# A change to a kernel

A Trainium2 kernel in raw Bass. Each change is traced through the code before it is run; then its result is given, and at the end why.

## The inputs

From the reference program:

~~~python
D_MODEL = 1024
BATCH = 1
SEQ = 512
DEPTH = 2
CHUNK = 64
Q_BLOCK = 128
N_BUCKETS = 32
MAX_DISTANCE = 128
EPS = 1e-6
A_HEADS = D_MODEL // 256
A_QK_DIM = 64
A_V_DIM = 2 * A_QK_DIM
A_WIDTH = A_HEADS * A_V_DIM
CONV_CH = D_MODEL // 2
CONV_WIDTH = 31
EVEN_IN = 3 * A_WIDTH + 2 * CONV_CH
GLA_HEADS = 4
GLA_KEY = D_MODEL // 2
GLA_VAL = D_MODEL
GLA_DK = GLA_KEY // GLA_HEADS
GLA_DV = GLA_VAL // GLA_HEADS
GATE_RANK = 16
GATE_TAU = 16.0
ODD_IN = 2 * GLA_KEY + 2 * GLA_VAL + GATE_RANK
PEER_HEADS = 8
N_KEYS = 128
N_EXPERTS = N_KEYS * N_KEYS
PEER_TOPK = 16
PEER_KEY_DIM = 256
PEER_HALF = PEER_KEY_DIM // 2
TOKEN_BLOCK = 128
kernel_name = "hybrid_diffattn_conformer_gla_peer"
_drawn_inputs = setup_inputs
def setup_inputs(seed: int = 0) -> dict:
    key = jax.random.key(seed)
    ks = iter(jax.random.split(key, 32))
    f32 = jnp.float32
    n_even = (DEPTH + 1) // 2
    n_odd = DEPTH // 2
    def nrm(shape, scale):
        return jax.random.normal(next(ks), shape, f32) * scale
    def gain(shape):
        return 1.0 + nrm(shape, 0.02)
    return {
        "x": nrm((BATCH, SEQ, D_MODEL), 1.0),
        "rel_bias": nrm((N_BUCKETS, A_HEADS), 0.1),
        "ln_mix": gain((DEPTH, D_MODEL)),
        "ln_ffn": gain((DEPTH, D_MODEL)),
        "even_w_in": nrm((n_even, D_MODEL, EVEN_IN), D_MODEL ** -0.5),
        "lam_q1": nrm((n_even, A_QK_DIM), 0.1),
        "lam_k1": nrm((n_even, A_QK_DIM), 0.1),
        "lam_q2": nrm((n_even, A_QK_DIM), 0.1),
        "lam_k2": nrm((n_even, A_QK_DIM), 0.1),
        "subln_g": gain((n_even, A_V_DIM)),
        "conv_w": nrm((n_even, CONV_WIDTH, CONV_CH), CONV_WIDTH ** -0.5),
        "conv_b": nrm((n_even, CONV_CH), 0.02),
        "conv_ln_g": gain((n_even, CONV_CH)),
        "conv_ln_b": nrm((n_even, CONV_CH), 0.02),
        "even_w_out": nrm((n_even, A_WIDTH + CONV_CH, D_MODEL), (A_WIDTH + CONV_CH) ** -0.5),
        "odd_w_in": nrm((n_odd, D_MODEL, ODD_IN), D_MODEL ** -0.5),
        "w_gate2": nrm((n_odd, GATE_RANK, GLA_KEY), GATE_RANK ** -0.5),
        "b_gate2": nrm((n_odd, GLA_KEY), 0.1),
        "gla_norm_g": gain((n_odd, GLA_DV)),
        "odd_w_out": nrm((n_odd, GLA_VAL, D_MODEL), GLA_VAL ** -0.5),
        "peer_w_query": nrm((DEPTH, D_MODEL, PEER_HEADS * PEER_KEY_DIM), D_MODEL ** -0.5),
        "peer_sub_keys": nrm((DEPTH, PEER_HEADS, 2, N_KEYS, PEER_HALF), PEER_HALF ** -0.5),
        "peer_u": nrm((DEPTH, N_EXPERTS, D_MODEL), D_MODEL ** -0.5),
        "peer_v": nrm((DEPTH, N_EXPERTS, D_MODEL), 0.25),
        "ln_final": gain((D_MODEL,)),
    }
def setup_inputs(seed=0):
    import zlib
    import numpy as np
    out = dict(_drawn_inputs(seed))
    spreads = {}
    factors = {'lam_q1': 63.302,
     'conv_ln_g': 2.825,
     'conv_ln_b': 3.035,
     'gla_norm_g': 14.551,
     'ln_final': 8.117,
     'ln_ffn': 3.034,
     'subln_g': 2.951}
    for name, (base, spread) in spreads.items():
        noise = np.random.default_rng([zlib.crc32(name.encode()), seed]).standard_normal(out[name].shape)
        drawn = base * np.exp(spread * noise) if base else spread * noise
        out[name] = __import__('jax').numpy.asarray(drawn.astype(out[name].dtype))
    for name, factor in factors.items():
        out[name] = (out[name] * factor).astype(out[name].dtype)
    return out
~~~

## The kernel

This version passes the check below. Parts that the changes do not touch are left out, as marked.

~~~python
import math
from contextlib import ExitStack
import numpy as np
import concourse.bass as bass
from concourse import mybir
F32 = mybir.dt.float32
BF16 = mybir.dt.bfloat16
U32 = mybir.dt.uint32
ALU = mybir.AluOpType
ACT = mybir.ActivationFunctionType
AX = mybir.AxisListType.X
P = 128
D = 1024
T = 512
KD = D // P
TT = T // P
EPS = 1e-6
HEADS = 4
DV = 128
QK = 64
CT = 4
TAPS = 31
LAM_INIT = 0.8 - 0.6 * math.exp(0.0)
NEG = -1e30
CHUNK = 64
# ... lines 26 to 32 stand in the diff
REL = 640
TPG = 4
NG = NK // TPG
# ... lines 36 to 38 left out
GT = 1
TD = T - GT * P
DT = TT - GT
# ... lines 42 to 50 left out
C_GAIN = 0
# ... lines 52 to 54 left out
C_LNG = C_CONVB + CT
C_LNB = C_LNG + CT
C_GLAG = C_LNB + CT
C_LAM = C_GLAG + 2
NCOL = C_LAM + 4
K_ID = 0
# ... lines 61 to 65 left out
A_RAW = 0
# ... lines 67 to 75 left out
def build(nc, x_d, cols_d, const_d, hot_d, relb_d, wmix_d, wz_d, wg2_d, wq_d, u_d, ur0_d, ur1_d, v0_d, v1_d,
# ... lines 77 to 82 left out
    with ExitStack() as ctx:
# ... lines 84 to 88 left out
        xnT = sb("xnT", [P, KD, T])
        xnh = sb("xnh", [P, KD, TD], BF16)
        xnl = sb("xnl", [P, KD, TD], BF16)
        cols = sb("cols", [P, NCOL])
        const = sb("const", [P, NCONST])
        iota_2 = sb("iota_2", [P, P, 2], BF16)
        zeros = sb("zeros", [P, T], BF16)
        epsc = sb("epsc", [P, 1])
# ... lines 97 to 101 left out
        std = sb("std", [P, TT])
        rstd = sb("rstd", [P, TT])
# ... lines 104 to 111 left out
        hss = sb("hss", [P, 16])
        hstd = sb("hstd", [P, 16])
        hrstd = sb("hrstd", [P, 16])
        dcy = sb("dcy", [P, HEADS, NCH])
        arena = sb("arena", [P, ARENA])
        ps = ctx.enter_context(nc.psum_tensor("ps", [P, 8, 512], F32))
# ... lines 118 to 129 left out
        ident = const[:, K_ID:K_ID + P]
# ... lines 131 to 134 left out
        wblk = [view(A_RAW + 4096 * s, KD, 512) for s in range(2)]
# ... lines 136 to 162 left out
        g_qT = view(8192, HEADS, T)
        g_k = view(10240, TT, 512)
        g_v = view(12288, TT, D)
        g_g = view(16384, TT, D)
        g_nla = view(20480, TT, 512)
        g_dec = view(22528, TT, 512)
        g_st = view(24576, NCH, HEADS, DVG)
        g_rl = view(24576, TT, 512)
        g_ab = view(26624, TT, 512)
        g_oT = view(32768, KD, T)
        g_z = view(36864, T)
        g_w2 = view(37376, T)
# ... lines 175 to 211 left out
        f_g = view(0, D)
        f_y = view(4096, TT, D)
        consts_in = sem("consts_in")
        x_in = [sem(f"x_in{tt}") for tt in range(TT)]
        lnf_in = sem("lnf_in")
        wg2_in = sem("wg2_in")
# ... lines 218 to 221 left out
        w_in = [sem(f"w_in{s}") for s in range(2)]
# ... lines 223 to 225 left out
        pool_prep = sem("pool_prep")
        norm_std = sem("norm_std")
        xs_ready = sem("xs_ready")
        xt_done = sem("xt_done")
        xt_low = sem("xt_low")
        xt_high = sem("xt_high")
        xn_split = sem("xn_split")
        p_done = sem("p_done")
        p_free = sem("p_free")
        o_done = sem("o_done")
        o_free = sem("o_free")
        tr_done = sem("tr_done")
        tr_free = sem("tr_free")
# ... lines 239 to 258 left out
        hstd_ready = sem("hstd_ready")
        heads_ready = sem("heads_ready")
        lg_abs = sem("lg_abs")
        nla_ready = sem("nla_ready")
        kdec_ready = sem("kdec_ready")
        kv_done = sem("kv_done")
        st_ready = sem("st_ready")
# ... lines 266 to 300 left out
        out_done = sem("out_done")
        block = ctx.enter_context(nc.Block())
        NB0, NB1 = 7, 9
# ... lines 304 to 316 stand in the diff
                sp.dma_start(x[:, tt], x_d[tt * P:(tt + 1) * P]).then_inc(x_in[tt], 16)
            x_load(0)
            sp.dma_start(const[:], const_d).then_inc(consts_in, 16)
            sp.dma_start(cols[:], cols_d).then_inc(consts_in, 16)
# ... lines 321 to 323 left out
            x_load(2)
            x_load(3)
            def block_load(b):
# ... lines 327 to 333 stand in the diff
            def peer_loads(L):
                T0, G0 = STREAM * L, 2 * NG * L
                def head_load(h):
                    sp.wait_ge(s_done, h + (PH * L + 1))
                    sp.dma_start(qk_w, wq_d[L, h]).then_inc(wq_in, 16)
                if L == 0:
                    sp.wait_ge(p_done, U0)
                else:
                    sp.wait_ge(kdec_ready, TT)
# ... lines 343 to 348 left out
                def stream_load(src, g, s):
                    sp.wait_ge(hi_ready, T0 + TPG * (g - 1))
                    sp.wait_ge(lo_ready, T0 + TPG * (g - 1))
                    sp.dma_start(rawf[s], src).then_inc(raw_in[s], 16)
# ... lines 353 to 381 left out
            skewed = bass.AP(skew_d.tensor, P - 1, [[REL - 1, P], [P * REL, HEADS], [1, T]])
# ... lines 383 to 386 left out
            sp.wait_ge(hi_ready, STREAM)
            sp.wait_ge(lo_ready, STREAM)
            block_load(NB0)
# ... lines 390 to 396 stand in the diff
            sp.wait_ge(hi_ready, 2 * STREAM)
            sp.wait_ge(lo_ready, 2 * STREAM)
            sp.dma_start(f_g, lnf_d).then_inc(lnf_in, 16)
            for tt in range(TT):
                sp.wait_ge(xs_ready, 4 * TT + tt + 1)
                sp.dma_start(out_d[tt * P:(tt + 1) * P], f_y[:, tt]).then_inc(y_out, 16)
            sp.wait_ge(y_out, 16 * TT)
        @block.gpsimd
        def _(pool):
            pool.memset(m_up[:, :, 0:TAPS - 1], 0.0).then_inc(pool_prep, 1)
# ... lines 407 to 412 left out
                at = bass.IndirectOffsetOnAxis(ap=eidx[:, g % P:g % P + 1], axis=0)
                pool.indirect_dma_start(ring[n % NBUF], None, ur_d[L] if g < P else vr_d[L], at).then_inc(gat_in[n % NBUF], 16)
            for g in range(2 * P):
# ... lines 416 to 422 stand in the diff
        def _(act):
            act.sem_inc(g_read, 2)
# ... lines 425 to 431 left out
            def norm_tile(k, tt):
                if k == 0:
                    act.wait_ge(x_in[tt], 16)
                else:
                    act.wait_ge(x_new, TT * (k - 1) + tt + 1)
                act.activation((m_xs if k == 0 else xs)[:, tt], x[:, tt], ACT.Square, accum_out=ss[:, tt:tt + 1])
                act.drain()
                act.activation(std[:, tt:tt + 1], ss[:, tt:tt + 1], ACT.Sqrt, bias=epsc[:], scale=1.0 / D).then_inc(norm_std, 1)
            def norm_low(k, tt):
                act.wait_ge(xt_done, 2 * (TT * k + tt) + 1)
                for kd in range(KD // 2):
                    last = act.activation(xnT[:, kd, tt * P:(tt + 1) * P], ps[:, turn_bank(k, tt), kd * P:(kd + 1) * P], ACT.Copy,
                                          scale=cols[:, C_GAIN + KD * k + kd:C_GAIN + KD * k + kd + 1])
                last.then_inc(xt_low, 1)
# ... lines 446 to 451 left out
            unit = [0]
            def unit_out(dst, func=ACT.Copy, scale=1.0, rows=P):
                j = unit[0]
                unit[0] += 1
                act.wait_ge(p_done, j + 1)
                act.activation(dst, ps[0:rows, j % 2], func, scale=scale).then_inc(p_free, 1)
            def mixer0():
# ... lines 459 to 476 left out
                def exps(u):
                    act.wait_ge(nm_ready, u + 1)
                    n = P * (u // HEADS + 1)
                    for s in range(2):
                        act.activation(m_e[u % 3][:, s, 0:n], m_e[u % 3][:, s, 0:n], ACT.Exp, scale=-1.0,
                                       bias=nmax[:, u, s:s + 1], accum_out=esum[:, u, s:s + 1]).then_inc(e_ready, 1)
                def evac(u):
# ... lines 484 to 487 left out
                    act.activation(m_pT[:, u % 2, 0:n], ps[:, 6, 0:n], ACT.Copy).then_inc(pt_out, 1)
# ... lines 489 to 494 left out
                def heads_root(at):
                    act.drain()
                    act.activation(hstd[:, at], hss[:, at], ACT.Sqrt, bias=epsc[:], scale=1.0 / DV).then_inc(hstd_ready, 1)
                exps(0)
                for u in range(16):
# ... lines 500 to 504 left out
                    if u == 3:
                        j = unit[0]
                        unit[0] += 1
                        act.wait_ge(p_done, j + 1)
                        act.activation(m_std, ps[:, j % 2], ACT.Sqrt, bias=epsc[:], scale=1.0 / (CT * P)).then_inc(cstd_ready, 1)
                        act.drain().then_inc(p_free, 1)
                    if u == 4:
                        unit_out(m_v[:, 1])
                    if u == 6:
                        for ct in range(CT):
                            act.wait_ge(cn_ready, ct + 1)
                            act.activation(m_cat[:, CT + ct], m_y[:, ct], ACT.Silu, bias=cols[:, C_LNB + ct:C_LNB + ct + 1],
                                           scale=cols[:, C_LNG + ct:C_LNG + ct + 1]).then_inc(conv_out, 1)
# ... lines 518 to 530 left out
                heads_root(slice(12, 16))
                for tt in range(TT):
                    act.wait_ge(tr_done, tt + 1)
                    act.activation(m_cat[:, 0:HEADS, tt * P:(tt + 1) * P], ps[:, 2 + tt].rearrange("p (h t) -> p h t", h=HEADS),
# ... lines 535 to 541 stand in the diff
                    act.wait_ge(p_done, j + 1)
                    act.activation(g_rl[:, tt], ps[:, j % 2], ACT.Relu, scale=-1.0)
                    act.activation(g_ab[:, tt], ps[:, j % 2], ACT.Abs).then_inc(p_free, 1)
                act.drain()
# ... lines 546 to 552 stand in the diff
                j = unit[0]
                unit[0] += 1
                act.wait_ge(p_done, j + 1)
                act.activation(dcy[:].rearrange("p h c -> p (h c)"), ps[:, j % 2, 0:HEADS * NCH], ACT.Exp,
                               scale=-1.0 / TAU).then_inc(p_free, 1)
                for tt in range(TT):
                    unit_out(g_k[:, tt])
# ... lines 560 to 575 stand in the diff
                if first is not None:
                    act.wait_ge(raw_in[s // TPG], first)
                act.wait_ge(tile_used, n + 1)
                act.activation(hi[:, s], raw[s // TPG][:, s % TPG], ACT.Copy).then_inc(hi_ready, 1)
            def peer(L):
# ... lines 581 to 604 left out
                def queries_out(h):
                    act.wait_ge(q_done, h + (PH * L + 1))
                    act.activation(qT.rearrange("p a b -> p (a b)"), ps[:, 2:4].rearrange("p a b -> p (a b)"),
                                   ACT.Copy).then_inc(q_out, 1)
                def scores_out(h):
                    act.wait_ge(s_done, h + (PH * L + 2))
                    act.wait_ge(topk_done, h + (PH * L + 1))
                    act.activation(sc.rearrange("p a s n -> p (a s n)"), ps[:, 4:6].rearrange("p a b -> p (a b)"),
                                   ACT.Copy).then_inc(s_out, 1)
                def gates_out(b):
# ... lines 615 to 618 left out
                    act.activation(gst[c % 2].rearrange("p g (q t) -> p (g q) t", q=TPG)[:, :, (b % 4) * BT:(b % 4 + 1) * BT],
                                   ps[:, at:at + 2].rearrange("p a (t n) -> p n (a t)", t=4),
                                   ACT.Copy).then_inc(g_read, 1)
# ... lines 622 to 664 left out
        def _(dve):
# ... lines 666 to 675 left out
            def norm_tile(k, tt):
                dve.wait_ge(norm_std, TT * k + tt + 1)
                dve.reciprocal(rstd[:, tt:tt + 1], std[:, tt:tt + 1])
                dve.drain()
                dve.tensor_scalar((m_xs if k == 0 else xs)[:, tt], x[:, tt], rstd[:, tt:tt + 1], None, ALU.mult).then_inc(xs_ready, 1)
            def norm_high(k, tt):
                dve.wait_ge(xt_done, 2 * (TT * k + tt) + 2)
                for kd in range(KD // 2, KD):
                    at = (kd - KD // 2) * P
                    last = dve.tensor_scalar(xnT[:, kd, tt * P:(tt + 1) * P], ps[:, turn_bank(k, tt) + 1, at:at + P],
                                             cols[:, C_GAIN + KD * k + kd:C_GAIN + KD * k + kd + 1], None, ALU.mult)
                last.then_inc(xt_high, 1)
            def norm_split(k, tt):
                norm_high(k, tt)
                if tt >= GT:
                    dve.wait_ge(xt_low, TT * k + tt + 1)
                    src, at = xnT[:, :, tt * P:(tt + 1) * P], slice((tt - GT) * P, (tt - GT + 1) * P)
# ... lines 693 to 697 left out
            def project_out(m):
                for tt in range(TT):
                    for dh in range(2):
                        j = outs[0]
                        outs[0] += 1
                        dve.wait_ge(o_done, j + 1)
                        xp = x[:, tt, dh * 512:(dh + 1) * 512]
                        dve.tensor_tensor(xp, xp, ps[:, j % 2], ALU.add).then_inc(o_free, 1)
                        if tt and dh == 0:
                            norm_split(2 * m + 1, tt - 1)
                    dve.drain().then_inc(x_new, 1)
                    norm_tile(2 * m + 1, tt)
            def mixer0():
# ... lines 711 to 755 left out
                def combine(u):
# ... lines 757 to 763 left out
                    dve.scalar_tensor_tensor(e1, e2, ratio[:, u:u + 1], e1, ALU.mult, ALU.add).then_inc(p_ready, 1)
                def values_out(u):
                    dve.wait_ge(ao_done, u + 1)
                    dve.tensor_scalar(m_ao[:, u // HEADS, (u % HEADS) * DV:(u % HEADS + 1) * DV], ps[:, 7, 0:DV],
                                      einv[:, u, 0:1], None, ALU.mult).then_inc(ao_out, 1)
                def scale_heads(tt):
                    for h in range(HEADS):
                        u = HEADS * tt + h
                        a = m_ao[:, tt, h * DV:(h + 1) * DV]
                        dve.tensor_scalar(a, a, hrstd[:, u:u + 1], None, ALU.mult).then_inc(heads_ready, 1)
                logits(0)
                logits(1)
                for u in range(16):
                    combine(u)
                    if u == 0:
                        dve.wait_ge(st_done, 1)
                        for ct in range(CT):
                            dve.scalar_tensor_tensor(m_y[:, ct], ps[:, 7], -1.0 / (CT * P), m_y[:, ct],
                                                     ALU.mult, ALU.add).then_inc(yc_ready, 1)
# ... lines 783 to 792 left out
                    if u == 5:
                        for ct in range(CT):
                            dve.tensor_tensor(m_y[:, ct], m_y[:, ct], m_rs, ALU.mult).then_inc(cn_ready, 1)
                values_out(14)
                dve.wait_ge(hstd_ready, 1)
# ... lines 798 to 801 left out
                scale_heads(1)
                scale_heads(2)
                dve.wait_ge(hstd_ready, 2)
                dve.reciprocal(hrstd[:, 12:16], hstd[:, 12:16])
                dve.drain()
                scale_heads(3)
                project_out(0)
            def mixer1():
                dve.wait_ge(lg_abs, 1)
                dve.tensor_tensor(g_nla, g_rl, g_ab, ALU.add).then_inc(nla_ready, 1)
# ... lines 812 to 846 stand in the diff
            def split_lo(n, s, first):
                if first is not None:
                    dve.wait_ge(raw_in[s // TPG], first)
                dve.wait_ge(hi_ready, n + 1)
                dve.tensor_tensor(lo[:, s], raw[s // TPG][:, s % TPG], hi[:, s], ALU.subtract).then_inc(lo_ready, 1)
            def peer(L):
# ... lines 853 to 877 left out
                def sums(count):
                    for _ in range(count):
                        if taken[0] < 2 * P:
                            row, g = taken_in()
                            dve.scalar_tensor_tensor(x[:, 0], row, cf[:, g:g + 1], x[:, 0], ALU.mult, ALU.add).then_inc(gat_free, 1)
# ... lines 883 to 988 left out
                def hots(b):
# ... lines 990 to 996 left out
                    dve.tensor_tensor(hot[1], hot[1], along(2, b), ALU.mult).then_inc(oh_ready, 1)
                def scale(k):
# ... lines 999 to 1030 left out
                for k in range(NG):
# ... lines 1032 to 1043 left out
                    else:
                        if k == HG_GROUP:
                            assert taken[0] == P
                            dve.wait_ge(hg_act, L + 1)
                            dve.tensor_tensor(cf, hg, gt[:, 0], ALU.mult)
                            dve.drain()
# ... lines 1050 to 1077 stand in the diff
            peer(1)
        @block.tensor
        def _(pe):
# ... lines 1081 to 1083 left out
            unit = [0]
            outs = [0]
            def turned(k, tt):
                if k == 0 and tt == 3:
                    pe.wait_ge(xt_low, TT * k + 1)
                    pe.wait_ge(xt_high, TT * k + 1)
                if k % 2 and tt >= 2:
                    pe.wait_ge(xt_low, TT * k + tt - 1)
                    pe.wait_ge(xt_high, TT * k + tt - 1)
                pe.wait_ge(xs_ready, TT * k + tt + 1)
                for kd in range(KD):
                    at = kd % (KD // 2) * P
                    last = pe.transpose(ps[:, turn_bank(k, tt) + kd // (KD // 2), at:at + P],
                                        (m_xs if k == 0 else xs)[:, tt, kd * P:(kd + 1) * P], ident)
                    if kd % (KD // 2) == KD // 2 - 1:
                        last.then_inc(xt_done, 1)
            def all_turned(k):
                pe.wait_ge(xt_low, TT * (k + 1))
                pe.wait_ge(xt_high, TT * (k + 1))
            def arrived(b):
                pe.wait_ge(w_in[b % 2], 16 * (b // 2 + 1))
            def unit_bank():
                j = unit[0]
                unit[0] += 1
                if j >= 2:
                    pe.wait_ge(p_free, j - 1)
                return ps[:, j % 2]
            def by_columns(b, c, cols_of=P):
                arrived(b)
                bank = unit_bank()
                at = slice(c * P, c * P + cols_of)
                for kd in range(KD):
                    last = pe.matmul(bank[0:cols_of], wblk[b % 2][:, kd, at], xnT[:, kd], start=kd == 0, stop=kd == KD - 1)
                last.then_inc(p_done, 1)
            def by_tokens(b, tt):
                arrived(b)
                bank = unit_bank()
                at = slice(tt * P, (tt + 1) * P)
# ... lines 1122 to 1128 stand in the diff
                    for dh in range(2):
                        b = b0 + dh
                        j = outs[0]
                        outs[0] += 1
                        if j >= 2:
                            pe.wait_ge(o_free, j - 1)
                        at = slice(tt * P, (tt + 1) * P)
                        for n, (kd, done, count) in enumerate(order):
                            if tt == 0 and n < begun:
                                continue
                            if dh == 0 and count[tt]:
                                pe.wait_ge(done, count[tt])
                            last = pe.matmul(ps[:, j % 2], src[:, kd, at], wblk[b % 2][:, kd], start=n == 0, stop=n == KD - 1)
# ... lines 1142 to 1150 stand in the diff
                pe.matmul(ps[:, 1, 256:258], ones[0:QK], lamp[:], start=True, stop=True).then_inc(setup_mm, 1)
                pe.wait_ge(hot_in, 16)
                pe.matmul(ps[:, 0], relb8[:].rearrange("p h j -> p (h j)"), m_hot[0:32, 0:512], start=True, stop=True)
                pe.matmul(ps[:, 1, 0:REL - 512], relb8[:].rearrange("p h j -> p (h j)"), m_hot[0:32, 512:REL], start=True, stop=True).then_inc(setup_mm, 1)
                for tt in range(TT):
                    turned(0, tt)
                all_turned(0)
# ... lines 1158 to 1166 left out
                pe.wait_ge(p_free, 16)
# ... lines 1168 to 1185 left out
                def values(u):
                    i, h = u // HEADS, u % HEADS
                    pe.wait_ge(pt_out, u + 1)
                    if u == 0:
                        pe.wait_ge(yc_ready, CT)
                    else:
                        pe.wait_ge(ao_out, u)
                    if h == 0:
                        pe.wait_ge(p_free, (17, 19, 20, 21)[i])
# ... lines 1195 to 1198 left out
                def v_part(bank, tt, first, count):
# ... lines 1200 to 1202 left out
                    if first + count == KD:
                        last.then_inc(p_done, 1)
# ... lines 1205 to 1211 left out
                def heads(tt):
                    for h in range(HEADS):
                        pe.wait_ge(heads_ready, HEADS * tt + h + 1)
                        last = pe.transpose(ps[:, 2 + tt, h * P:(h + 1) * P], m_ao[:, tt, h * DV:(h + 1) * DV], ident)
                    last.then_inc(tr_done, 1)
# ... lines 1217 to 1227 left out
                for u in range(16):
# ... lines 1229 to 1233 left out
                    if u == 1:
                        bank = unit_bank()
# ... lines 1236 to 1238 left out
                        last.then_inc(p_done, 1)
# ... lines 1240 to 1255 left out
                    if u == 11:
                        pe.wait_ge(p_free, U0)
# ... lines 1258 to 1262 left out
                heads(0)
                heads(1)
                def other_heads():
# ... lines 1266 to 1283 stand in the diff
                    bank = unit_bank()
                    pe.matmul(bank, const[:, K_SFX:K_SFX + P], g_nla[:, tt], start=True, stop=True).then_inc(p_done, 1)
                bank = unit_bank()
                for h in range(HEADS):
                    for tt in range(TT):
# ... lines 1289 to 1313 stand in the diff
                        for c in range(2):
                            at = slice(c * CHUNK, (c + 1) * CHUNK)
                            last = pe.matmul(ps[at, 4 + 2 * (tt % 2) + h // 2, (h % 2) * DVG:(h % 2 + 1) * DVG],
# ... lines 1317 to 1330 stand in the diff
                    for kd in range(KD):
                        last = pe.matmul(ps[:, 2 + s, at], wq[:, kd, s * P:(s + 1) * P], xnT[:, kd, at],
                                         start=kd == 0, stop=kd == KD - 1)
                    return last
                halves = slice(0, T // 2), slice(T // 2, T)
                pe.wait_ge(wq_in, 16 * (PH * L + 1))
                pe.wait_ge(xt_low, TT * (2 * L + 1) + 2)
                pe.wait_ge(xt_high, TT * (2 * L + 1) + 2)
                queries(0, halves[0])
                turned(2 * L + 1, TT - 1)
# ... lines 1341 to 1343 left out
                queries(1, halves[1]).then_inc(q_done, 1)
                pe.wait_ge(xn_split, DT * (L + 1))
# ... lines 1346 to 1421 left out
                def group(i, s):
                    pe.wait_ge(clo_ready, i * 2 + (NG * L + s + 3))
                    for q in range(TPG):
# ... lines 1425 to 1427 left out
                        for tt in range(DT):
                            last = products(s, q, tt, False)
                        last.then_inc(tile_used, 1)
                def last_group():
                    pe.wait_ge(clo_ready, NG * (L + 1) + 2)
                    pe.wait_ge(hi_ready, T0 + STREAM)
                    pe.wait_ge(lo_ready, T0 + STREAM)
                    for tt in range(DT):
                        for q in range(TPG):
# ... lines 1437 to 1451 stand in the diff
                group(NG // 2 - 1, 0)
                last_group()
# ... lines 1454 to 1457 left out
def kernel(**inputs):
    import concourse.bacc as bacc
    from concourse.bass_utils import run_bass_kernel_spmd
    def arr(name):
        return np.ascontiguousarray(inputs[name])
# ... lines 1463 to 1470 left out
    cols = np.concatenate([
# ... lines 1472 to 1477 left out
    s, t = np.arange(P)[:, None], np.arange(P)[None, :]
    const = np.concatenate([
        np.eye(P), np.tile(np.arange(P), (P, 1)), (s > t) & (s // CHUNK == t // CHUNK), np.ones((P, P)),
        s // CHUNK == np.arange(2)[None, :]], axis=1).astype(f32)
    rel = np.arange(REL) - (T - 1)
    far = np.abs(rel)
    large = 8 + (np.log(np.maximum(far, 1).astype(f32) / f32(8)) / f32(math.log(16.0)) * f32(8)).astype(np.int32)
    bucket = np.where(rel > 0, 16, 0) + np.where(far < 8, far, np.minimum(large, 15))
    hot = (np.arange(32)[:, None] == bucket[None, :]).astype(f32)
    w_in, w_odd = arr("even_w_in")[0], arr("odd_w_in")[0]
# ... lines 1488 to 1495 stand in the diff
    u = arr("peer_u").reshape(2, NK, NG, TPG, KD, P).transpose(0, 2, 5, 3, 4, 1).reshape(2, NG, P, TPG * D)
    v0, v1 = arr("peer_v").reshape(2, NK, NG, TPG * D)
    ur0, ur1 = arr("peer_u")
    gffn = np.broadcast_to(arr("ln_ffn")[:, None], (2, P, D))
    lnf = np.broadcast_to(arr("ln_final"), (P, D))
    nc = bacc.Bacc("TRN2", target_bir_lowering=False, num_devices=1)
    arrays, aps = {}, []
    for name, a in dict(x=arr("x")[0], cols=cols, const=const, hot=hot, relb=arr("rel_bias"), wmix=wmix, wz=wz,
                        wg2=wg2, wq=wq, u=u, ur0=ur0, ur1=ur1, v0=v0, v1=v1,
# ... lines 1505 to 1512 left out
~~~

## The check

Each version is built for the chip and then run in the instruction-level simulator with its race detector on. The run must end, and the outputs must be finite and agree with the reference within bounds. A version can fail by a data race, a semaphore race, a deadlock, NaN or inf, wrong values, a read of memory that it has not written, or a refusal by the build. The simulator fills memory that was never written with NaN and refuses most reads of bytes that still belong to an earlier tile. The race detector takes semaphore waits and drains, with what follows from them, as order. Queue order serves between TensorE's matmuls and transposes, except in the row-tile case below; on another engine it does not order a compute instruction's write after an earlier compute instruction's read, whatever the distance. It also counts as data races, when nothing orders them, two engines on one PSUM bank and 32-partition quadrant, reads included; two matmuls from different row tiles of one tiling mode into one bank and quadrant; and two Pool instructions in which different Q7 cores both read or both write the same 16 partitions, the cores being counted from each operand's start partition. A wait on an engine's compute instruction covers its earlier compute instructions. Most reads of SBUF or PSUM bytes last written under another tensor's name are refused, padding included.

## Change 1, to the kernel above

~~~diff
--- before.py
+++ after.py
@@ -26,7 +26,9 @@
 NCH = T // CHUNK
 DVG = 256
 RANK = 16
+ZR = 32
 TAU = 16.0
+GLA_KEYS = 512
 PH = 8
 TOPK = 16
 NK = 128
@@ -304,13 +306,15 @@
         Z_BLOCK = NB0
         U0 = 21
         CONST_DMAS = 16 * 3
-        ends = [4, 8, 12, 16, U0, None, None] + [U0 + n for n in (1, 9, 18, 22, 26, 30, 34)]
+        ends = [4, 8, 12, 16, U0, None, None] + [U0 + n for n in (3, 9, 18, 22, 26, 30, 34)]
         used_at = [(p_done, n) for n in ends] + [(o_done, 12), (o_done, 16)]
         used_at[5:7] = [(o_done, 4), (o_done, 8)]
         def turn_bank(k, tt):
             if k == 2:
                 return 2 * tt
             return 4 + 2 * (tt % 2) if k % 2 else 2 + 2 * (tt % 3)
+        def turn_heads(tt):
+            return 6 if tt == TT - 1 else 2
         @block.sync
         def _(sp):
             def x_load(tt):
@@ -327,7 +331,7 @@
                 if b >= 2:
                     sp.wait_ge(*used_at[b - 2])
                 if b == Z_BLOCK:
-                    sp.dma_start(wblk[b % 2][:, :, 0:RANK], wz_d).then_inc(w_in[b % 2], 16)
+                    sp.dma_start(wblk[b % 2][:, :, 0:ZR], wz_d).then_inc(w_in[b % 2], 16)
                 else:
                     n = b if b < Z_BLOCK else b - 1
                     sp.dma_start(wblk[b % 2], wmix_d[n]).then_inc(w_in[b % 2], 16)
@@ -390,7 +394,7 @@
             block_load(NB0 + 1)
             sp.wait_ge(tile_used, STREAM + RING)
             sp.wait_ge(pool_prep, 2)
-            sp.dma_start(g_w2[0:RANK + 1], wg2_d).then_inc(wg2_in, 16)
+            sp.dma_start(g_w2, wg2_d).then_inc(wg2_in, 16)
             for b in range(NB0 + 2, NB0 + NB1):
                 block_load(b)
             peer_loads(1)
@@ -416,7 +420,7 @@
                 gather(0, g)
             pool.wait_ge(tile_used, STREAM + RING)
             pool.wait_ge(gat_free, 2 * P)
-            pool.memset(g_z[0:RANK + 1], 1.0).then_inc(pool_prep, 1)
+            pool.memset(g_z, 0.0).then_inc(pool_prep, 1)
             for g in range(2 * P):
                 gather(1, g)
         @block.scalar
@@ -535,7 +539,13 @@
                                    ACT.Copy, scale=subg[:, 0:1]).then_inc(tr_free, 1)
             def mixer1():
                 norm(2)
-                unit_out(g_z[0:RANK], rows=RANK)
+                for h in range(2):
+                    unit_out(g_qT[:, h], scale=float(P) ** -0.5)
+                j = unit[0]
+                unit[0] += 1
+                act.wait_ge(p_done, j + 1)
+                act.wait_ge(pool_prep, 2)
+                act.activation(g_z, ps[:, j % 2], ACT.Identity, bias=ident[:, RANK:RANK + 1]).then_inc(p_free, 1)
                 for tt in range(TT):
                     j = unit[0]
                     unit[0] += 1
@@ -546,7 +556,7 @@
                 act.activation(g_ab, g_ab, ACT.Exp, scale=-1.0)
                 act.drain()
                 act.activation(g_ab, g_ab, ACT.Ln, bias=1.0).then_inc(lg_abs, 1)
-                for h in range(HEADS):
+                for h in range(2, HEADS):
                     unit_out(g_qT[:, h], scale=float(P) ** -0.5)
                 for tt in range(TT):
                     unit_out(g_dec[:, tt], ACT.Exp, scale=-1.0 / TAU)
@@ -560,16 +570,38 @@
                 for b in range(2):
                     for tt in range(TT):
                         unit_out(g_v[:, tt, b * 512:(b + 1) * 512])
-                for b in range(2):
-                    for tt in range(TT):
-                        unit_out(g_g[:, tt, b * 512:(b + 1) * 512], ACT.Silu)
-                for tt in range(TT):
+                def squares(tt):
                     act.wait_ge(go_done, tt + 1)
                     for h in range(HEADS):
                         act.activation(g_junk, ps[:, 4 + 2 * (tt % 2) + h // 2, (h % 2) * DVG:(h % 2 + 1) * DVG],
                                        ACT.Square, accum_out=hss[:, tt * HEADS + h:tt * HEADS + h + 1]).then_inc(go_ss, 1)
                         act.drain()
-                act.activation(hstd[:], hss[:], ACT.Sqrt, bias=epsc[:], scale=1.0 / DVG).then_inc(hstd_ready, 1)
+                def heads_root(pair):
+                    at = slice(2 * HEADS * pair, 2 * HEADS * (pair + 1))
+                    act.activation(hstd[:, at], hss[:, at], ACT.Sqrt, bias=epsc[:], scale=1.0 / DVG).then_inc(hstd_ready, 1)
+                def heads_out(tt):
+                    act.wait_ge(tr_done, TT + tt + 1)
+                    src = ps[:, turn_heads(tt) + 1].rearrange("p (a b t) -> p a b t", a=2, b=2)
+                    dst = g_oT[:, KD // 2:KD, tt * P:(tt + 1) * P].rearrange("p (a b) t -> p a b t", b=2)
+                    for b in range(2):
+                        last = act.activation(dst[:, :, b], src[:, :, b], ACT.Copy, scale=cols[:, C_GLAG + b:C_GLAG + b + 1])
+                    last.then_inc(tr_free, 1)
+                for n in range(2 * TT):
+                    b, tt = n // TT, n % TT
+                    unit_out(g_g[:, tt, b * 512:(b + 1) * 512], ACT.Silu)
+                    if n == 1:
+                        squares(0)
+                    if n == 2:
+                        squares(1)
+                    if n == 5:
+                        heads_root(0)
+                        squares(2)
+                    if n == 6:
+                        squares(3)
+                        heads_out(0)
+                heads_root(1)
+                for tt in range(1, TT):
+                    heads_out(tt)
             def arrival(L, n):
                 return 16 * (16 * 2 * L + n // RING + 1 - (L + 1) * (n % RING == 0))
             def split_hi(n, s, first):
@@ -812,35 +844,54 @@
                 for tt in range(TT):
                     dve.wait_ge(p_free, U0 + 1 + TT + HEADS + TT + 1 + tt + 1)
                     dve.tensor_tensor(g_k[:, tt], g_k[:, tt], g_dec[:, tt], ALU.mult).then_inc(kdec_ready, 1)
-                for c in range(NCH):
-                    for h in range(HEADS):
-                        n = c * 2 + h // 2
-                        dve.wait_ge(kv_done, n + 1)
-                        kv = ps[:, 2 + n % 2, (h % 2) * DVG:(h % 2 + 1) * DVG]
-                        if c == 0:
-                            dve.tensor_copy(g_st[:, c, h], kv).then_inc(st_ready, 1)
-                        else:
-                            dve.wait_ge(st_ready, HEADS * (c - 1) + h + 1)
-                            dve.scalar_tensor_tensor(g_st[:, c, h], g_st[:, c - 1, h], dcy[:, h, c:c + 1], kv,
-                                                     ALU.mult, ALU.add).then_inc(st_ready, 1)
-                for tt in range(TT):
+                def states(n):
+                    hp, i = n // TT, n % TT
+                    dve.wait_ge(kv_done, n + 1)
+                    for c in (2 * i, 2 * i + 1):
+                        for h in (2 * hp, 2 * hp + 1):
+                            kv = ps[:, 2 + c % 2, (h % 2) * DVG:(h % 2 + 1) * DVG]
+                            if c == 0:
+                                dve.tensor_copy(g_st[:, c, h], kv).then_inc(st_ready, 1)
+                            else:
+                                dve.wait_ge(st_ready, 4 * n + h % 2 + (1 if c % 2 else -1))
+                                dve.scalar_tensor_tensor(g_st[:, c, h], g_st[:, c - 1, h], dcy[:, h, c:c + 1], kv,
+                                                         ALU.mult, ALU.add).then_inc(st_ready, 1)
+                def gated_heads(tt):
                     dve.wait_ge(go_ss, HEADS * (tt + 1))
-                    dve.wait_ge(p_free, U0 + 1 + TT + HEADS + TT + 1 + TT + 2 * TT + 2 * TT)
+                    dve.wait_ge(p_free, U0 + 1 + TT + HEADS + TT + 1 + TT + 2 * TT + TT + tt + 1)
                     for b in range(2):
                         g = g_g[:, tt, b * 512:(b + 1) * 512]
                         dve.tensor_tensor(g, g, ps[:, 4 + 2 * (tt % 2) + b], ALU.mult).then_inc(go_out, 1)
-                dve.wait_ge(hstd_ready, 3)
-                dve.reciprocal(hrstd[:], hstd[:])
-                dve.drain()
-                for tt in range(TT):
+                def scale_heads(tt):
+                    if tt % 2 == 0:
+                        at = slice(HEADS * tt, HEADS * (tt + 2))
+                        dve.wait_ge(hstd_ready, 3 + tt // 2)
+                        dve.reciprocal(hrstd[:, at], hstd[:, at])
+                    dve.drain()
                     for h in range(HEADS):
                         g = g_g[:, tt, h * DVG:(h + 1) * DVG]
                         dve.tensor_scalar(g, g, hrstd[:, tt * HEADS + h:tt * HEADS + h + 1], None,
                                           ALU.mult).then_inc(heads_ready, 1)
-                for kd in range(KD):
-                    dve.wait_ge(tr_done, HEADS + kd + 1)
-                    dve.tensor_scalar(g_oT[:, kd], ps[:, 2 + kd % 2], cols[:, C_GLAG + kd % 2:C_GLAG + kd % 2 + 1], None,
-                                      ALU.mult).then_inc(tr_free, 1)
+                def heads_out(tt):
+                    dve.wait_ge(tr_done, TT + tt + 1)
+                    src = ps[:, turn_heads(tt)].rearrange("p (a b t) -> p a b t", a=2, b=2)
+                    dst = g_oT[:, 0:KD // 2, tt * P:(tt + 1) * P].rearrange("p (a b) t -> p a b t", b=2)
+                    for b in range(2):
+                        last = dve.tensor_scalar(dst[:, :, b], src[:, :, b], cols[:, C_GLAG + b:C_GLAG + b + 1], None, ALU.mult)
+                    last.then_inc(tr_free, 1)
+                for n in range(2 * TT):
+                    states(n)
+                gated_heads(0)
+                gated_heads(1)
+                scale_heads(0)
+                scale_heads(1)
+                gated_heads(2)
+                heads_out(0)
+                gated_heads(3)
+                scale_heads(2)
+                scale_heads(3)
+                for tt in range(1, TT):
+                    heads_out(tt)
                 project_out(1)
             def arrival(L, n):
                 return 16 * (16 * 2 * L + n // RING + 1 - (L + 1) * (n % RING == 0))
@@ -1050,28 +1101,30 @@
                         sums(4)
                 assert taken[0] == 2 * P
                 dve.drain().then_inc(x_new, 1)
+                if L == 0:
+                    norm_tile(2, 0)
                 for tt in range(GT, TT):
                     dve.wait_ge(out_done, DT * L + tt)
                     xp = x[:, tt].rearrange("p (a b) -> p a b", a=2)
                     dve.tensor_tensor(xp, xp, ps[:, 2 * tt:2 * tt + 2], ALU.add).then_inc(x_new, 1)
                     dve.drain()
-                    closing(L, tt - 1)
-                closing(L, TT - 1)
-            def closing(L, tt):
+                    if L == 0:
+                        norm_high(2, tt - 1)
+                        norm_tile(2, tt)
+                    else:
+                        closing(tt - 1)
                 if L == 0:
-                    norm_tile(2, tt)
-                    if tt:
-                        norm_high(2, tt - 1)
-                    if tt == TT - 1:
-                        norm_high(2, tt)
+                    norm_high(2, TT - 1)
                 else:
-                    dve.wait_ge(norm_std, 4 * TT + tt + 1)
-                    dve.reciprocal(rstd[:, tt:tt + 1], std[:, tt:tt + 1])
-                    if tt == 0:
-                        dve.wait_ge(lnf_in, 16)
-                    dve.drain()
-                    dve.scalar_tensor_tensor(f_y[:, tt], x[:, tt], rstd[:, tt:tt + 1], f_g, ALU.mult,
-                                             ALU.mult).then_inc(xs_ready, 1)
+                    closing(TT - 1)
+            def closing(tt):
+                dve.wait_ge(norm_std, 4 * TT + tt + 1)
+                dve.reciprocal(rstd[:, tt:tt + 1], std[:, tt:tt + 1])
+                if tt == 0:
+                    dve.wait_ge(lnf_in, 16)
+                dve.drain()
+                dve.scalar_tensor_tensor(f_y[:, tt], x[:, tt], rstd[:, tt:tt + 1], f_g, ALU.mult,
+                                         ALU.mult).then_inc(xs_ready, 1)
             mixer0()
             peer(0)
             mixer1()
@@ -1122,7 +1175,7 @@
                 for kd in range(KD):
                     last = pe.matmul(bank, xnT[:, kd, at], wblk[b % 2][:, kd], start=kd == 0, stop=kd == KD - 1)
                 last.then_inc(p_done, 1)
-            def project_out(m, b0, src, order, begun=0, between=None):
+            def project_out(m, b0, src, order, between, begun=0):
                 for dh in range(2):
                     arrived(b0 + dh)
                 for tt in range(TT):
@@ -1142,9 +1195,9 @@
                         last.then_inc(o_done, 1)
                         if tt and dh == 0:
                             if tt == 1:
-                                pe.wait_ge(tr_free, HEADS + KD * m)
+                                pe.wait_ge(tr_free, HEADS + 2 * TT * m)
                             turned(2 * m + 1, tt - 1)
-                    if tt == 0 and between:
+                    if tt == 0:
                         between()
             def mixer0():
                 pe.wait_ge(prep, 1)
@@ -1266,18 +1319,37 @@
                     heads(2)
                     heads(3)
                 project_out(0, 5, m_cat, [(CT + ct, conv_out, (ct + 1, 0, 0, 0)) for ct in range(CT)]
-                            + [(h, tr_free, (1, 2, 4, 4)) for h in range(HEADS)], begun=CT, between=other_heads)
+                            + [(h, tr_free, (1, 2, 4, 4)) for h in range(HEADS)], other_heads, begun=CT)
             def mixer1():
-                b = Z_BLOCK
-                pe.wait_ge(pool_prep, 2)
-                by_columns(b, 0, RANK)
+                b = Z_BLOCK + 1
+                def q_half(bank, h, at):
+                    for kd in range(KD):
+                        last = pe.matmul(bank[:, at], wblk[b % 2][:, kd, h * P:(h + 1) * P], xnT[:, kd, at],
+                                         start=kd == 0, stop=kd == KD - 1)
+                    return last
+                halves = slice(0, T // 2), slice(T // 2, T)
+                pe.wait_ge(xt_low, TT * 2 + 2)
+                pe.wait_ge(xt_high, TT * 2 + 2)
+                arrived(b)
+                q_banks = unit_bank(), unit_bank()
+                q_half(q_banks[0], 0, halves[0])
+                turned(2, TT - 1)
+                q_half(q_banks[1], 1, halves[0])
+                all_turned(2)
+                for h in range(2):
+                    q_half(q_banks[h], h, halves[1]).then_inc(p_done, 1)
+                arrived(Z_BLOCK)
+                bank = unit_bank()
+                for kd in range(KD):
+                    at = slice(kd % 4 * ZR, (kd % 4 + 1) * ZR)
+                    last = pe.matmul(bank[at], wblk[Z_BLOCK % 2][:, kd, 0:ZR], xnT[:, kd], start=kd < 4, stop=kd >= 4)
+                last.then_inc(p_done, 1)
                 pe.wait_ge(p_free, unit[0])
                 pe.wait_ge(wg2_in, 16)
                 for tt in range(TT):
                     bank = unit_bank()
-                    pe.matmul(bank, g_z[0:RANK + 1, tt * P:(tt + 1) * P], g_w2[0:RANK + 1], start=True, stop=True).then_inc(p_done, 1)
-                b += 1
-                for h in range(HEADS):
+                    pe.matmul(bank, g_z[:, tt * P:(tt + 1) * P], g_w2, start=True, stop=True).then_inc(p_done, 1)
+                for h in range(2, HEADS):
                     by_columns(b, h)
                 pe.wait_ge(nla_ready, 1)
                 for tt in range(TT):
@@ -1289,25 +1361,21 @@
                         last = pe.matmul(bank[:, h * NCH + 2 * tt:h * NCH + 2 * tt + 2], g_nla[:, tt, h * P:(h + 1) * P],
                                          const[:, K_IND:K_IND + 2], start=True, stop=True)
                 last.then_inc(p_done, 1)
-                for _ in range(5):
-                    b += 1
-                    for tt in range(TT):
-                        by_tokens(b, tt)
-                pe.wait_ge(p_free, unit[0])
-                pe.wait_ge(kdec_ready, TT)
-                for c in range(NCH):
-                    at = slice((c % 2) * CHUNK, (c % 2 + 1) * CHUNK)
-                    for hp in range(2):
-                        n = 2 * c + hp
-                        if n >= 2:
-                            pe.wait_ge(st_ready, 2 * (n - 1))
-                        for h in (2 * hp, 2 * hp + 1):
-                            last = pe.matmul(ps[:, 2 + n % 2, (h % 2) * DVG:(h % 2 + 1) * DVG],
-                                             g_k[at, c // 2, h * P:(h + 1) * P], g_v[at, c // 2, h * DVG:(h + 1) * DVG],
+                def chunk_sums(n):
+                    hp, i = n // TT, n % TT
+                    if n:
+                        pe.wait_ge(st_ready, 4 * n)
+                    else:
+                        pe.wait_ge(kdec_ready, TT)
+                    for h in (2 * hp, 2 * hp + 1):
+                        for c in (2 * i, 2 * i + 1):
+                            at = slice(c % 2 * CHUNK, (c % 2 + 1) * CHUNK)
+                            last = pe.matmul(ps[:, 2 + c % 2, (h % 2) * DVG:(h % 2 + 1) * DVG],
+                                             g_k[at, i, h * P:(h + 1) * P], g_v[at, i, h * DVG:(h + 1) * DVG],
                                              start=True, stop=True)
-                        last.then_inc(kv_done, 1)
-                for tt in range(TT):
-                    pe.wait_ge(st_ready, HEADS * 2 * (tt + 1))
+                    last.then_inc(kv_done, 1)
+                def readout(tt):
+                    pe.wait_ge(st_ready, 4 * (TT + tt + 1))
                     if tt >= 2:
                         pe.wait_ge(go_out, 2 * (tt - 1))
                     for h in range(HEADS):
@@ -1317,14 +1385,43 @@
                                              g_qT[:, h, tt * P + c * CHUNK:tt * P + (c + 1) * CHUNK], g_st[:, 2 * tt + c, h],
                                              start=True, stop=True)
                     last.then_inc(go_done, 1)
-                for kd in range(KD):
-                    for tt in range(TT):
-                        pe.wait_ge(heads_ready, 16 + HEADS * tt + kd // 2 + 1)
-                        if kd >= 2 and tt == 0:
-                            pe.wait_ge(tr_free, HEADS + kd - 1)
-                        last = pe.transpose(ps[:, 2 + kd % 2, tt * P:(tt + 1) * P], g_g[:, tt, kd * P:(kd + 1) * P], ident)
+                def heads(tt):
+                    pe.wait_ge(heads_ready, 16 + HEADS * (tt + 1))
+                    if tt == 1 or tt == 2:
+                        pe.wait_ge(tr_free, HEADS + 2 * tt)
+                    for kd in range(KD):
+                        at = kd % (KD // 2) * P
+                        last = pe.transpose(ps[:, turn_heads(tt) + kd // (KD // 2), at:at + P], g_g[:, tt, kd * P:(kd + 1) * P], ident)
                     last.then_inc(tr_done, 1)
-                project_out(1, b + 1, g_oT, [(kd, tr_free, (HEADS + kd + 1, 0, 0, 0)) for kd in range(KD)])
+                for tt in range(TT):
+                    by_tokens(b + 1, tt)
+                for tt in range(TT):
+                    by_tokens(b + 2, tt)
+                for tt in range(TT):
+                    by_tokens(b + 3, tt)
+                    if tt == 0:
+                        pe.wait_ge(p_free, U0 + 14 + TT + TT)
+                    chunk_sums(tt)
+                for tt in range(TT):
+                    by_tokens(b + 4, tt)
+                    if tt == 0:
+                        pe.wait_ge(p_free, U0 + 14 + TT + 2 * TT)
+                    chunk_sums(TT + tt)
+                    if 1 <= tt < 3:
+                        readout(tt - 1)
+                for tt in range(TT):
+                    by_tokens(b + 5, tt)
+                    if 1 <= tt < 3:
+                        readout(tt + 1)
+                    if tt == 2:
+                        heads(0)
+                heads(1)
+                pe.wait_ge(p_free, unit[0])
+                def other_heads():
+                    heads(2)
+                    heads(3)
+                project_out(1, b + 6, g_oT, [(kd, tr_free, (6, 8, 12, 12) if kd == 0 else (0, 0, 0, 0)) for kd in range(KD)],
+                            other_heads)
             def peer(L):
                 T0 = STREAM * L
                 def queries(s, at):
@@ -1437,15 +1534,11 @@
                             last = products(1, q, tt, q == TPG - 1)
                             if tt == DT - 1:
                                 last.then_inc(tile_used, 1)
-                        if tt < DT - 1:
-                            pe.drain().then_inc(out_done, 1)
-                        if tt == 1 and L == 0:
-                            turned(2, 0)
-                    pe.drain().then_inc(out_done, 1)
-                    if L == 0:
-                        for tt in range(GT, TT):
+                            if L == 0 and tt == 0 and q == 1:
+                                turned(2, 0)
+                        pe.drain().then_inc(out_done, 1)
+                        if L == 0 and tt:
                             turned(2, tt)
-                        all_turned(2)
                 with pe.Fori(0, NG // 2 - 1) as i:
                     for s in range(2):
                         group(i, s)
@@ -1488,8 +1581,12 @@
     glu = w_in[:, 1536:].reshape(D, 2, 2, 2 * P).transpose(0, 2, 1, 3).reshape(D, -1)
     wmix = np.concatenate([blocks(glu), blocks(w_in[:, :1536]), blocks(arr("even_w_out")[0]),
                            blocks(w_odd[:, :3072]), blocks(arr("odd_w_out")[0])])
-    wz = w_odd[:, 3072:].reshape(KD, P, RANK).transpose(1, 0, 2)
-    wg2 = np.concatenate([arr("w_gate2")[0], arr("b_gate2")])
+    wz = np.zeros((P, KD, ZR), f32)
+    wz[:, :, 0:RANK] = w_odd[:, 3072:].reshape(KD, P, RANK).transpose(1, 0, 2)
+    wg2 = np.zeros((P, GLA_KEYS), f32)
+    for g in range(P // ZR):
+        wg2[ZR * g:ZR * g + RANK] = arr("w_gate2")[0]
+    wg2[RANK] = arr("b_gate2")[0]
     wq = arr("peer_w_query").reshape(2, KD, P, PH, 2 * P).transpose(0, 3, 2, 1, 4).reshape(2, PH, P, -1)
     sk = arr("peer_sub_keys").transpose(0, 1, 4, 2, 3).reshape(2, PH, P, -1)
     wq = np.concatenate([wq, sk], axis=3)
~~~

### Trace

1. Hunks in order.
   - Constants ZR=32 and GLA_KEYS=512.
   - `ends` entry U0+1 becomes U0+3; `turn_heads` is new (bank 6 for tile 3, else 2).
   - The z weights become 32 columns. `g_w2` and `g_z` cover all 128 partitions, and the memset is 0.0.
   - ACT mixer1: two q units come first, z uses Identity plus an ident bias, and squares, roots and half of the heads_out move into the g loop.
   - DVE mixer1: states by head pair, and gated_heads, scale_heads and heads_out per tile.
   - DVE peer tail: `norm_tile(2,0)` moves before the out_done waits, and closing is split.
   - PE: project_out signature and the `HEADS+2*TT*m` count; mixer1 is reordered with chunk_sums, readout and heads; last_group places the turns.
   - Host: wz is padded, and wg2 is padded and replicated.

2. Block accounting. PE units past U0=21 are q0,q1 (2), z (3), gates (7), q2,q3 (9), suffix (13), dcy (14), k (18), v (22, 26), g (30, 34). `ends` holds 3, 9, 18, 22, 26, 30, 34, so each reload follows the last reader of its slot. ACT consumes in the same order: q, q, z, four relu/abs, two q, four g_dec, dcy, k, v, g. Nothing is off by one.

3. z arithmetic. `bank[at]` with kd%4 gives partitions 0, 32, 64, 96. kd 0..3 start and 4..7 stop, so each quadrant holds kd and kd+4. On trn2 the Trainium skill's PSUM page has a start clear only the written quadrants, so the four groups in one bank do not erase each other. All four use K=128, so no row tiles differ, and start partition 96 with 32 columns is a legal column tile. Padding columns 16..31 are zero weights, so all 128 rows are written. Identity adds `ident[:, 16]`, which is 1 at partition 16 only. wg2 repeats the gate rows at 32g..32g+15 and holds the bias at row 16. The product sums the four partials plus bias: the right value.

4. Removed `pe.wait_ge(pool_prep, 2)` at mixer1's head: are the `g_qT` writes now unprotected over peer's arena? ACT writes them after p_done 22. That increment follows all of PE's peer matmuls, and `all_turned(2)`, hence DVE's drained x_new and all gathers it consumed. The earlier readers are covered. `g_z` gets `act.wait_ge(pool_prep, 2)`, and PE waits `p_free >= 24` before reading it; `g_w2` is covered by wg2_in.

5. Last group, L=0. PE at tt=0, q=1 calls `turned(2,0)`, waiting xs_ready 9. Does DVE need out_done first? No: `norm_tile(2, 0)` now precedes the loop and needs only norm_std from ACT, which needs x_new 5 from the drain. The target banks are 0 and 1, while the adds read 2..7, so the open sums are untouched. Then out_done 1: DVE adds tile 1, norm_high(2,0), norm_tile(2,1). PE at tt=1 gives out_done 2, then turned(2,1) into banks 2,3 after xs_ready 10, which follows the add that read them. tt=2 gives out_done 3, then turned(2,2). For L=1 out_done still rises three times. `xs[:,0]` was already overwritten by ACT's Square on x_new alone, so the early DVE write opens no earlier overwrite of that area.

6. q halves. j=21 is bank 1 and j=22 bank 0. PE waits xt_low and xt_high 10: tiles 0 and 1 of k=2 are in xnT, exactly columns 0..255, and banks 0,1 are evacuated. `turned(2,3)` goes to banks 6,7 after xs_ready 12, past the tile 3 add. Second halves follow all_turned. The restart of a bank at columns 256..511 clears bits but keeps finished data. DVE reaches norm_high(2,3) without waiting on q, so no cycle forms.

7. chunk_sums. For n=0, c=0 uses rows 0..63 into bank 2 and c=1 rows 64..127 into bank 3; different row tiles never share a bank within n. n=1 waits st_ready 4, when DVE has read all four results. n=4 waits 16; n=7 waits 28. Inputs: n=0 waits kdec_ready 4 and p_free U0+22 (first v half); n=4 waits U0+26 (second). The counts match step 2.

8. states. Increments in n are 4n+1, 4n+2 (even c), 4n+3, 4n+4 (odd c). Odd c, h%2=0 waits 4n+1, and h%2=1 waits 4n+2. Even c in n=1 waits 3 and 4, the previous odd chunk's pair. n=4 starts with copies for c=0. Each read-after-write has its wait. g_st covers g_rl and g_ab, whose last reader is nla_ready's instruction, ahead of every kv_done.

9. readout. Tile 0 waits st_ready 20 (states(4)), tile 3 waits 32. Tiles 2 and 3 reuse banks 4,5 and 6,7 after go_out 2 and 4. gated_heads waits go_ss 4(tt+1), so ACT and DVE do not read a bank together.

10. Cycle hunt over the g loop. ACT n=1 squares(0) needs readout(0), issued after by_tokens(12,1) and chunk_sums(5); its states need no later ACT work. n=5 squares(2) needs readout(2), which needs gated(0) at p_free U0+31, given by n=4. n=6 squares(3) needs gated(1) at U0+32, given by n=5. Then ACT heads_out(0) waits tr_done 5; PE heads(0) needs heads_ready 20, from scale_heads(0) on hstd_ready 3, raised at n=5. PE issues heads(0) before by_tokens(13,3). DVE gated(2) needs U0+33, from n=6, and gated(3) needs U0+34, after ACT's heads_out(0), which needs only scale_heads(0). The chain is acyclic.

11. heads. tr_free 6 gates heads(1), 8 gates heads(2); heads(3) goes to banks 6,7, last read by gated(3), ordered by heads_ready 32. Project waits 6, 8, 12, 12 hold: no tile 2 increment can occur before 8. heads(2) needs hstd_ready 4 from heads_root(1) and DVE's heads_out(1), neither awaiting project_out. `turned(3,0)` waits tr_free 12. Before the output projection uses banks 0,1, PE waits p_free unit[0].

12. Same-engine hazards. scale_heads drains on every call, covering gated writes and the reciprocal. Squares drain before each root. The (a b t) split gives kd=2a+b with gain b on both halves, matching kd%2; DVE reads bank 2 or 6, ACT 3 or 7.

13. `g_junk` has its address in left-out lines. Squares(0) now overlaps chunk_sums(6) and (7), which still read g_k and g_v, so its placement matters; the printed lines neither place it there nor clear it. The ACT `norm` order is also left out; xt_low 10 counts tiles 0 and 1.

14. Weighing: no printed line yields a fault. The riskiest new access is heads(0)/heads(1) reusing banks 2,3 amid the g phase, closed by readout's `st_ready` 32 and `tr_free` 6. The remaining doubt is `g_junk`. The forecast is a pass.

Verdict before the run: it passes the check (chance of passing: 80 in 100).

### Result

The version passed the check. It also gave the right result on a Trainium2 chip.

## Why change 1 passed

A near version failed with a data race:

~~~text
PsumBankConflict: PSUM bank conflict (core 0): PE WRITE(ps) and the earlier Activation READ(ps) both use PSUM bank 0, partitions 0-31, and nothing orders them: the earlier instruction is Activation instruction #759 and engine PE is only synchronized with Activation instructions through #758.
Prior Instruction I-4166 : ACT Activation wait:S[p_done]>=55 out=[dt.float32@arena_set+19968:[[39808, 128], [1, 512]]] in=[dt.float32@ps_set:[[4096, 128], [1, 512]], 0, 1, 0] func=ActivationFunctionType.Silu  update:S[p_free]++1
[cut]
~~~

From that version to this one:

~~~diff
--- before.py
+++ after.py
@@ -1417,4 +1417,5 @@
                         heads(0)
                 heads(1)
+                pe.wait_ge(p_free, unit[0])
                 def other_heads():
                     heads(2)
~~~

The easiest place to break is the hand-over of PSUM banks 0 and 1 from the projection units to the output projection. These rotate under separate counters: units wait on `p_free`, `project_out` on `o_free`. The last g unit is the 55th, j=54, in bank 0. The first output product of mixer1 has `outs` j=8, also bank 0, and its `o_free` 7 says nothing about that unit.

The near version lacks `pe.wait_ge(p_free, unit[0])` after `heads(1)`. Its message names the Silu waiting `p_done` 55, writing arena+19968 = 16384+3·1024+512, so g tile 3, second half. ACT runs `heads_out(0)` at n=6, before that Silu. PE's `tr_free` 6 therefore covers ACT only to `heads_out(0)`, likely #758, and #759 stays unordered. `arrived` helps no further: block 15's load waits `p_done` 55, the product finished rather than read.

With the line, PE waits `p_free` 55, raised by that Silu. Before the change, the same wait stood ahead of the chunk sums, after all units. The rule comes from the message and the Trainium skill's PSUM page: two engines on one bank and quadrant need an order, reads included.

The other reuses hold too: `heads_ready` 20 follows DVE's last state read of banks 2 and 3, and `tr_free` 6 and 8 gate the next tiles.

The trace in hindsight. The forecast was right. Step 11 decided it: "Before the output projection uses banks 0,1, PE waits p_free unit[0]", which is exactly the line the near version lacks. It did not recount that the value is 55 or that `tr_free` 6 stops one ACT instruction short, and step 14 ranked banks 2 and 3 as riskier.

No step that carries the forecast is false. Step 1 is loose: of ACT's roots and `heads_out` calls only `heads_root(0)` and `heads_out(0)` stand in the g loop, while `heads_root(1)` and the other three `heads_out` calls follow it. The recounts hold: units to U0+34, `st_ready` 20 to 32, gates at U0+31 to U0+34, `tr_free` 6, 8 and 12.

Step 13 rested on left-out lines for `g_junk` and `norm`; the pass settles both for the simulator, and the chip run gave the right result.

To carry over. When evacuations on one engine are interleaved with its other work, check at each hand-over of a PSUM bank between two counters that the writer's waits cover the last evacuation, since a wait on an earlier increment may stop one instruction short.
